# A change to a kernel

A Trainium2 kernel in Tile for eight cores. Each change is traced through the code before it is run; then its result is given, and at the end why.

## The inputs

From the reference program:

~~~python
D_MODEL = 1024
BATCH = 1
SEQ = 256
DEPTH = 2
CTX_LEN = 256
GRID_W = 64
N_MIXERS = 4
ALPHA = (2 * DEPTH) ** 0.25
BETA = (8 * DEPTH) ** -0.25
LN_EPS = 1e-5
ATT_HEADS = 8
ATT_HEAD_DIM = D_MODEL // (2 * ATT_HEADS)
ROPE_THETA = 10000.0
Q_BLOCK = 128
POOL_WINDOWS = (2, 4, 8, 16)
POOL_GROUP = D_MODEL // len(POOL_WINDOWS)
FFT_GROUPS = 4
FFT_GROUP = D_MODEL // FFT_GROUPS
HY_BANDS = 16
HY_EMB = 2 * HY_BANDS + 1
HY_FILTER_HIDDEN = 64
HY_TARGET = 1e-2
HY_FAST = 0.3
HY_SLOW = 1.5
N_EXPERTS = 16
N_GROUPS = 4
EXPERTS_PER_GROUP = N_EXPERTS // N_GROUPS
TOP_K = 2
D_EXPERT = 1024
MOE_BLOCK = 256
kernel_name = "hybrid_diffusion_interleaved_moe_trunk"
~~~

The reference program's inputs, by name, type and shape, before any split over the cores:

~~~text
x: bfloat16 [1, 256, 1024]
c: bfloat16 [1, 1024]
ctx: bfloat16 [1, 256, 1024]
c_ctx: bfloat16 [1024]
mod_w: bfloat16 [2, 1024, 6144]
mod_b: bfloat16 [2, 6144]
ln_g: bfloat16 [2, 2, 1024]
ln_b: bfloat16 [2, 2, 1024]
attn_wqkv: bfloat16 [1, 1024, 3072]
attn_wo: bfloat16 [1, 1024, 1024]
attn_lam: bfloat16 [1, 4, 64]
attn_subln: bfloat16 [1, 128]
pool_w: bfloat16 [1, 4, 256, 256]
pool_scale: bfloat16 [1, 1024]
fnet_w: bfloat16 [0, 1024, 1024]
fnet_b: bfloat16 [0, 1024]
hy_win: bfloat16 [0, 1024, 3072]
hy_bin: bfloat16 [0, 3072]
hy_conv_w: bfloat16 [0, 3, 3072]
hy_conv_b: bfloat16 [0, 3072]
hy_f1: bfloat16 [0, 33, 64]
hy_fb1: bfloat16 [0, 64]
hy_f2: bfloat16 [0, 64, 64]
hy_fb2: bfloat16 [0, 64]
hy_f3: bfloat16 [0, 64, 2048]
hy_freq: bfloat16 [0, 64]
hy_skip: bfloat16 [0, 1024]
hy_wo: bfloat16 [0, 1024, 1024]
hy_bo: bfloat16 [0, 1024]
router_w: bfloat16 [1024, 16]
router_b: bfloat16 [16]
moe_wg: bfloat16 [2, 16, 1024, 1024]
moe_wu: bfloat16 [2, 16, 1024, 1024]
moe_wd: bfloat16 [2, 16, 1024, 1024]
~~~

## The kernel

This version passes the check below.

~~~python
import math
import numpy as np
import ml_dtypes
from concourse import mybir
import concourse.bass as bass
S8 = ("core_a", "core_b", "hbm")
GROUPS = [list(range(8))]
BF = mybir.dt.bfloat16
F32 = mybir.dt.float32
ALU = mybir.AluOpType
ACTF = mybir.ActivationFunctionType
AX = mybir.AxisListType
C = 128
ALPHA = 4 ** 0.25
EPS = 1e-5
LAM_INIT = 0.8 - 0.6 * math.exp(0.0)
def input_shard_spec():
    return {
        "c": (None, S8),
        "c_ctx": (S8,),
        "mod_w": (None, S8, None),
        "attn_wo": (None, S8, None),
        "moe_wg": (None, S8, None, None),
        "moe_wu": (None, S8, None, None),
        "moe_wd": (None, S8, None, None),
    }
def _tables():
    bf = ml_dtypes.bfloat16
    t = np.arange(256)
    half = 32
    inv = 10000.0 ** (-np.arange(0, half, 2, dtype=np.float32) / half)
    ar = (t // 64).astype(np.float32)[:, None] * inv
    ac = (t % 64).astype(np.float32)[:, None] * inv
    ang = np.concatenate([ar, ar, ac, ac], axis=-1)
    cos = np.cos(ang).T
    sin = np.sin(ang).T
    rope = np.concatenate([np.tile(cos, (2, 1)), np.tile(sin, (2, 1))], axis=1)
    perm = np.zeros((128, 128), np.float32)
    for m in range(128):
        b = m % 32
        if b < 16:
            perm[m + 16, m] = -1.0
        else:
            perm[m - 16, m] = 1.0
    ident = np.eye(128, dtype=np.float32)
    tri = (np.arange(128)[:, None] < np.arange(128)[None, :])
    p = np.arange(128)
    tok = [32 * (p // 16) + 16 * i + p % 16 for i in range(2)]
    order = lambda a, b: a < b
    iota = np.tile(np.arange(128, dtype=np.float32), (128, 1))
    consts = np.concatenate([ident, perm, tri.astype(np.float32), iota, rope], axis=1)
    pool = np.zeros((8, 128, 2, 4, 32), np.float32)
    for g, win in enumerate((2, 4, 8, 16)):
        A = np.zeros((256, 256), np.float64)
        for q in range(256):
            lo = min(max(q - win // 2, 0), 256)
            hi = min(max(q - win // 2 + win, 0), 256)
            A[q, lo:hi] += 1.0 / (hi - lo)
            A[q, q] -= 1.0
        for s in range(8):
            for i in range(2):
                pool[s, :, i, g, :] = A[32 * s:32 * s + 32][:, tok[i]].T
    return consts.astype(bf), pool.reshape(8, 128, 256).astype(bf)
def kernel(tc, ins, outs):
    nc = tc.nc
    consts_np, pool_np = _tables()
    consts_d = nc.inline_tensor(consts_np, name="k_consts")
    pool_d = nc.inline_tensor(pool_np, name="k_pool")
    pid = nc.sync.partition_id()
    V, A, G, PE, SP = nc.vector, nc.scalar, nc.gpsimd, nc.tensor, nc.sync
    def exchange(dst, src, **kw):
        with tc.collective(replica_groups=GROUPS, shared_outs=[dst], sems=1) as cc:
            (recv,) = cc.sems
            cc.remote_dma_broadcast_einops(dst, src, remote_sem=recv, **kw)
            cc.wait_inc(recv, 16, acquire=[dst])
    with tc.sbuf_pool(name="sb", bufs=1) as sb, tc.sbuf_pool(name="wp", bufs=32) as wp, tc.psum_pool(name="pp", bufs=8) as pp:
        ea_cm = tc.sbuf_pool(name="ea", bufs=1)
        ea = ea_cm.__enter__()
        cnt = [0]
        def bank(dt=F32):
            cnt[0] += 1
            return pp.tile([128, 512 if dt == F32 else 1024], dt, tag="b", name=f"bk{cnt[0]}")
        pools = [sb]
        def T(shape, dt, name):
            return pools[-1].tile(shape, dt, name=name)
        cT = T([128, 2], BF, "cT")
        A.dma_start(out=cT[:, 0:1], in_=ins["c"].rearrange("o p -> p o"))
        A.dma_start(out=cT[:, 1:2], in_=ins["c_ctx"].rearrange("(p o) -> p o", o=1))
        def load_mod(l, q):
            w = wp.tile([128, 2048], BF, tag="w", name=f"mw{l}{q}")
            SP.dma_start(out=w[:], in_=ins["mod_w"][l][:, 2048 * q:2048 * q + 2048])
            return w
        modw = [[load_mod(0, 0)], []]
        mslice = lambda l, j: modw[l][j // 16][:, 128 * (j % 16):128 * (j % 16) + 128]
        xr = wp.tile([128, 2, 1024], BF, tag="w", name="xr")
        cr = wp.tile([128, 2, 1024], BF, tag="w", name="cr")
        kc = T([128, 1024], BF, "kc")
        A.dma_start(out=kc[:], in_=consts_d[:, :])
        SP.dma_start(out=xr[:], in_=ins["x"][0].rearrange("(i p) d -> p i d", p=128))
        SP.dma_start(out=cr[:], in_=ins["ctx"][0].rearrange("(i p) d -> p i d", p=128))
        rowsA = ea.tile([128, 128], BF, name="rowsA")
        rowsB = ea.tile([41, 128], BF, name="rowsB")
        A.dma_start(out=rowsA[0:96], in_=ins["mod_b"].rearrange("l (s d) -> (l s) d", d=128))
        A.dma_start(out=rowsA[96:128], in_=ins["ln_g"].rearrange("l j (k d) -> (l j k) d", d=128))
        A.dma_start(out=rowsB[0:32], in_=ins["ln_b"].rearrange("l j (k d) -> (l j k) d", d=128))
        A.dma_start(out=rowsB[32:40], in_=ins["pool_scale"].rearrange("o (k d) -> (o k) d", d=128))
        A.dma_start(out=rowsB[40:41], in_=ins["attn_subln"][:, :])
        wqkv = ea.tile([128, 8, 3, 128], BF, name="wqkv")
        for s in range(3):
            SP.dma_start(
                out=wqkv[:, :, s, :],
                in_=ins["attn_wqkv"][0][:, bass.ds(pid * 128 + s * 1024, 128)].rearrange("(k p) f -> p k f", p=128),
            )
        xown = ea.tile([32, 1024], BF, name="xown")
        SP.dma_start(out=xown[:], in_=ins["x"][0][bass.ds(pid * 32, 32), :])
        poolA = T([128, 2, 4, 32], BF, "poolA")
        SP.dma_start(out=poolA[:].rearrange("p a b c -> p (a b c)"), in_=pool_d[bass.ds(pid, 1)].rearrange("o p f -> (o p) f"))
        lamb = ea.tile([128, 256], BF, name="lamb")
        A.dma_start(out=lamb[:], in_=ins["attn_lam"].rearrange("o a b -> o (a b)").broadcast_to([128, 256]))
        rwb = T([128, 8, 16], BF, "rwb")
        A.dma_start(out=rwb[:], in_=ins["router_w"].rearrange("(k p) e -> p k e", p=128))
        rbb = T([1, 16], BF, "rbb")
        A.dma_start(out=rbb[:], in_=ins["router_b"].rearrange("(o e) -> o e", o=1))
        modw[0] += [load_mod(0, 1), load_mod(0, 2)]
        wo = T([128, 1024], BF, "wo")
        SP.dma_start(out=wo[:], in_=ins["attn_wo"][0])
        def load_experts(l):
            res = []
            for e in range(2):
                mats = []
                for m in ("moe_wg", "moe_wu", "moe_wd"):
                    src = ins[m][l, e].rearrange("(k p) f -> p k f", p=128)
                    ch = []
                    for q in range(4):
                        w = wp.tile([128, 2, 1024], BF, tag="w", name=f"w{l}{e}{m}{q}")
                        SP.dma_start(out=w[:], in_=src[:, 2 * q:2 * q + 2, :])
                        ch.append(w)
                    mats.append(ch)
                res.append(mats)
            return res
        W0 = load_experts(0)
        ident = kc[:, 0:128]
        permT = kc[:, 128:256]
        tri = kc[:, 256:384]
        iota = kc[:, 384:512]
        cosT = kc[:, 512:768]
        sinT = kc[:, 768:1024]
        ones = T([128, 128], BF, "ones")
        V.memset(ones[:], 1.0)
        onesD = T([128, 128], BF, "onesD")
        V.memset(onesD[:], 1.0 / 1024)
        mhalf = T([128, 32], F32, "mhalf")
        V.memset(mhalf[:], -0.5)
        ones1 = T([1, 32], F32, "ones1")
        V.memset(ones1[:], 1.0)
        th = T([128, 2], F32, "th")
        A.activation(out=th[:], in_=cT[:], func=ACTF.Tanh, scale=0.5)
        s1 = T([128, 2], F32, "s1")
        V.scalar_tensor_tensor(out=s1[:], in0=th[:], scalar=1.0, in1=cT[:], op0=ALU.add, op1=ALU.mult)
        sc = T([128, 2], BF, "sc")
        V.tensor_scalar(out=sc[:], in0=s1[:], scalar1=0.5, scalar2=None, op0=ALU.mult)
        b = bank()
        for j in range(16):
            PE.matmul(b[:, 2 * j:2 * j + 2], mslice(0, j), sc[:], start=True, stop=True)
        mA = T([128, 32], F32, "mA")
        V.tensor_copy(mA[:], b[:, 0:32])
        mAall = T([128, 8, 32], F32, "mAall")
        exchange(mAall[:], mA[:], repeat="R p f -> S p R f")
        mAs = T([128, 16, 2], F32, "mAs")
        V.tensor_reduce(out=mAs[:].rearrange("p a b -> p (a b)"), in_=mAall[:].rearrange("p r f -> p f r"), axis=AX.X, op=ALU.add)
        constT = T([128, 169], F32, "constT")
        b = bank(BF)
        PE.transpose(b[:, 0:128], rowsA[:], ident)
        PE.transpose(b[:, 128:169], rowsB[:], ident[0:41, 0:41])
        V.tensor_copy(constT[:], b[:, 0:169])
        modb = lambda l: constT[:, l * 48:l * 48 + 48]
        lng = lambda l, j: constT[:, 96 + (l * 2 + j) * 8:96 + (l * 2 + j) * 8 + 8]
        lnb = lambda l, j: constT[:, 128 + (l * 2 + j) * 8:128 + (l * 2 + j) * 8 + 8]
        psc = constT[:, 160:168]
        subln = T([128, 1], F32, "subln")
        V.tensor_scalar(out=subln[:], in0=constT[:, 168:169], scalar1=1.0 - LAM_INIT, scalar2=None, op0=ALU.mult)
        mod1 = T([128, 2, 16], F32, "mod1")
        for v in range(2):
            V.tensor_add(mod1[:, v], mAs[:, :, v], modb(0)[:, 0:16])
            V.tensor_scalar(out=mod1[:, v, 8:16], in0=mod1[:, v, 8:16], scalar1=1.0, scalar2=None, op0=ALU.add)
        xT = ea.tile([128, 8, 512], BF, name="xT")
        for k2 in range(4):
            b = bank(BF)
            for kk in range(2):
                k = 2 * k2 + kk
                for i in range(2):
                    PE.transpose(b[:, kk * 512 + i * 128:kk * 512 + i * 128 + 128], xr[:, i, k * 128:k * 128 + 128], ident)
                    PE.transpose(b[:, kk * 512 + 256 + i * 128:kk * 512 + 256 + i * 128 + 128], cr[:, i, k * 128:k * 128 + 128], ident)
            eng = V.tensor_copy if k2 % 2 == 0 else A.copy
            eng(xT[:, 2 * k2:2 * k2 + 2, :], b[:].rearrange("p (a f) -> p a f", a=2))
        hT = ea.tile([128, 8, 512], BF, name="hT")
        for k in range(8):
            V.tensor_scalar(out=hT[:, k, 0:256], in0=xT[:, k, 0:256], scalar1=mod1[:, 0, 8 + k:9 + k], scalar2=mod1[:, 0, k:k + 1], op0=ALU.mult, op1=ALU.add)
            A.activation(out=hT[:, k, 256:512], in_=xT[:, k, 256:512], func=ACTF.Identity, scale=mod1[:, 1, 8 + k:9 + k], bias=mod1[:, 1, k:k + 1])
        b = bank(BF)
        for k in range(8):
            PE.transpose(b[:, 32 * k:32 * k + 32], xown[:, 128 * k:128 * k + 128], ident[0:32, 0:32])
        xa = T([128, 256], F32, "xa0")
        V.tensor_scalar(out=xa[:], in0=b[:, 0:256], scalar1=ALPHA, scalar2=None, op0=ALU.mult)
        lp = ea.tile([128, 2, 64], F32, name="lp")
        lv = lamb[:].rearrange("p (a b d) -> p a b d", a=2, b=2)
        V.tensor_mul(lp[:], lv[:, :, 0, :], lv[:, :, 1, :])
        ls = T([128, 2], F32, "ls")
        V.tensor_reduce(out=ls[:], in_=lp[:], axis=AX.X, op=ALU.add)
        le = T([128, 2], F32, "le")
        A.activation(out=le[:], in_=ls[:], func=ACTF.Exp)
        nlam = T([128, 1], F32, "nlam")
        V.tensor_sub(nlam[:], le[:, 1:2], le[:, 0:1])
        V.tensor_scalar(out=nlam[:], in0=nlam[:], scalar1=-LAM_INIT, scalar2=None, op0=ALU.add)
        bq = bank()
        bk = bank()
        for k in range(8):
            PE.matmul(bq[:, 0:256], wqkv[:, k, 0, :], hT[:, k, 0:256], start=(k == 0), stop=(k == 7))
        for k in range(8):
            PE.matmul(bk[:], wqkv[:, k, 1, :], hT[:, k, :], start=(k == 0), stop=(k == 7))
        qk = ea.tile([128, 512], BF, name="qk")
        A.copy(qk[:, 0:256], bq[:, 0:256])
        A.copy(qk[:, 256:512], bk[:, 0:256])
        kr = ea.tile([128, 512], BF, name="kr")
        qr = ea.tile([128, 256], BF, name="qr")
        A.copy(kr[:, 256:512], bk[:, 256:512])
        br = bank()
        PE.matmul(br[:, 0:256], permT, qk[:, 0:256], start=True, stop=True)
        PE.matmul(br[:, 256:512], permT, qk[:, 256:512], start=True, stop=True)
        t1 = ea.tile([128, 2, 256], F32, name="t1")
        t2 = ea.tile([128, 2, 256], F32, name="t2")
        V.tensor_mul(t1[:, 0], bq[:, 0:256], cosT)
        V.tensor_mul(t1[:, 1], bk[:, 0:256], cosT)
        V.tensor_mul(t2[:, 0], br[:, 0:256], sinT)
        V.tensor_mul(t2[:, 1], br[:, 256:512], sinT)
        G.tensor_add(qr[:], t1[:, 0], t2[:, 0])
        V.tensor_add(kr[:, 0:256], t1[:, 1], t2[:, 1])
        bv = bank()
        for kt in range(4):
            for k in range(8):
                PE.matmul(bv[:, 128 * kt:128 * kt + 128], hT[:, k, 128 * kt:128 * kt + 128], wqkv[:, k, 2, :], start=(k == 0), stop=(k == 7))
        vs = ea.tile([128, 512], BF, name="vs")
        A.copy(vs[:], bv[:])
        pr = ea.tile([128, 2, 2, 512], BF, name="pr")
        dg = ea.tile([128, 2, 2, 128], BF, name="dg")
        st = ea.tile([128, 4, 4], F32, name="st")
        for i in range(2):
            for n in range(2):
                u = 2 * i + n
                bs = bank()
                PE.matmul(bs[:], qr[64 * n:64 * n + 64, 128 * i:128 * i + 128], kr[64 * n:64 * n + 64, :], start=True, stop=True)
                V.reduce_max(out=st[:, u, 0:1], in_=bs[:], axis=AX.X)
                V.tensor_scalar(out=st[:, u, 1:2], in0=st[:, u, 0:1], scalar1=-0.125, scalar2=None, op0=ALU.mult)
                A.activation(out=pr[:, i, n], in_=bs[:], func=ACTF.Exp, scale=0.125, bias=st[:, u, 1:2], accum_out=st[:, u, 2:3])
                V.reciprocal(st[:, u, 3:4], st[:, u, 2:3])
                if n == 1:
                    V.tensor_mul(st[:, u, 3:4], st[:, u, 3:4], nlam[:])
                V.tensor_scalar(out=dg[:, i, n], in0=ident, scalar1=st[:, u, 3:4], scalar2=None, op0=ALU.mult)
        aT = ea.tile([128, 4, 256], BF, name="aT")
        for k2 in range(2):
            b = bank()
            for kk in range(2):
                kt = 2 * k2 + kk
                for i in range(2):
                    for n in range(2):
                        PE.matmul(b[:, kk * 256 + i * 128:kk * 256 + i * 128 + 128], pr[:, i, n, 128 * kt:128 * kt + 128], dg[:, i, n], start=(n == 0), stop=(n == 1))
            (V.tensor_copy if k2 == 0 else A.copy)(aT[:, 2 * k2:2 * k2 + 2, :], b[:].rearrange("p (a f) -> p a f", a=2))
        bo = bank()
        for i in range(2):
            for kt in range(4):
                PE.matmul(bo[:, 128 * i:128 * i + 128], aT[:, kt, 128 * i:128 * i + 128], vs[:, 128 * kt:128 * kt + 128], start=(kt == 0), stop=(kt == 3))
        osq = ea.tile([128, 128], F32, name="osq")
        rs = T([128, 2], F32, "rs")
        on = ea.tile([128, 2, 128], BF, name="on")
        for i in range(2):
            A.activation(out=osq[:], in_=bo[:, 128 * i:128 * i + 128], func=ACTF.Square, accum_out=rs[:, i:i + 1])
        rs2 = T([128, 2], F32, "rs2")
        V.tensor_scalar(out=rs2[:], in0=rs[:], scalar1=1.0 / 128, scalar2=EPS, op0=ALU.mult, op1=ALU.add)
        rs3 = T([128, 2], F32, "rs3")
        G.tensor_tensor(out=rs3[:], in0=rs2[:], in1=mhalf[:, 0:2], op=ALU.pow)
        b = bank(BF)
        for i in range(2):
            V.tensor_scalar(out=on[:, i], in0=bo[:, 128 * i:128 * i + 128], scalar1=rs3[:, i:i + 1], scalar2=None, op0=ALU.mult)
            PE.transpose(b[:, 128 * i:128 * i + 128], on[:, i], ident)
        oT = T([128, 256], BF, "oT")
        V.tensor_scalar(out=oT[:], in0=b[:, 0:256], scalar1=subln[:], scalar2=None, op0=ALU.mult)
        ea_cm.__exit__(None, None, None)
        la_cm = tc.tile_pool(name="la", bufs=1, reuse_waits="tile")
        la = la_cm.__enter__()
        mB = T([128, 80], F32, "mB")
        b = bank()
        for j in range(32):
            PE.matmul(b[:, j:j + 1], mslice(0, 16 + j), sc[:, 0:1], start=True, stop=True)
        V.tensor_copy(mB[:, 0:32], b[:, 0:32])
        mBall = T([128, 8, 32], F32, "mBall")
        exchange(mBall[:], mB[:, 0:32], repeat="R p f -> S p R f")
        M0 = T([128, 48], F32, "M0")
        V.tensor_reduce(out=M0[:, 16:48], in_=mBall[:].rearrange("p r f -> p f r"), axis=AX.X, op=ALU.add)
        V.tensor_add(M0[:, 16:48], M0[:, 16:48], modb(0)[:, 16:48])
        abuf = T([128, 8, 8, 32], BF, "abuf")
        arecv = T([128, 8, 256], BF, "arecv")
        def send_partial(banks):
            for q, bb in enumerate(banks):
                eng = V.tensor_copy if q % 2 == 0 else A.copy
                eng(abuf[:, :, 2 * q:2 * q + 2, :].rearrange("p s k t -> p k s t"), bb[:].rearrange("p (k s t) -> p k s t", k=2, s=8))
            exchange(arecv[:], abuf[:].rearrange("p s k t -> p s (k t)"), rearrange="R p S f -> S p R f")
            b = bank()
            for r in range(8):
                PE.matmul(b[:, 0:256], ident, arecv[:, r, :], start=(r == 0), stop=(r == 7))
            return b
        def bc(v):
            return v.unsqueeze(2).to_broadcast([128, 8, 32])
        def small(name, op):
            t = T([128, 8], F32, name)
            op(t[:])
            return t
        def r8(ap):
            return ap.rearrange("p (k t) -> p k t", k=8)
        lncnt = [0]
        def layer_norm(by, gate, xa_in):
            n = lncnt[0]
            lncnt[0] += 1
            yg = sb.tile([128, 256], F32, name=f"yg{n}", tag="yg")
            V.tensor_mul(r8(yg[:]), r8(by[:, 0:256]), bc(gate[:]))
            u = sb.tile([128, 256], F32, name=f"u{n}", tag="u")
            V.tensor_add(u[:], yg[:], xa_in[:])
            ub = sb.tile([128, 2, 256], BF, name=f"ub{n}", tag="ub")
            V.tensor_copy(ub[:, 0], u[:])
            A.activation(out=ub[:, 1], in_=u[:], func=ACTF.Square)
            b = bank()
            for k in range(8):
                PE.matmul(b[:, 0:64].rearrange("p (a t) -> p a t", a=2), onesD[:], ub[:, :, 32 * k:32 * k + 32], start=(k == 0), stop=(k == 7))
            mu = sb.tile([128, 64], F32, name=f"mu{n}", tag="mu")
            V.tensor_copy(mu[:], b[:, 0:64])
            var = sb.tile([128, 32], F32, name=f"var{n}", tag="var")
            V.tensor_mul(var[:], mu[:, 0:32], mu[:, 0:32])
            V.tensor_sub(var[:], mu[:, 32:64], var[:])
            V.tensor_scalar(out=var[:], in0=var[:], scalar1=0.0, scalar2=EPS, op0=ALU.max, op1=ALU.add)
            rstd = sb.tile([128, 32], F32, name=f"rstd{n}", tag="rstd")
            G.tensor_tensor(out=rstd[:], in0=var[:], in1=mhalf[:], op=ALU.pow)
            xc = sb.tile([128, 256], F32, name=f"xc{n}", tag="xc")
            bt = lambda ap: ap.unsqueeze(1).to_broadcast([128, 8, 32])
            V.tensor_sub(r8(xc[:]), r8(u[:]), bt(mu[:, 0:32]))
            xn = sb.tile([128, 256], F32, name=f"xn{n}", tag="xn")
            V.tensor_mul(r8(xn[:]), r8(xc[:]), bt(rstd[:]))
            return xn
        def affine(xn, g, b_, dt, name, eng=None):
            eng = eng or V
            t = sb.tile([128, 256], F32, name=name + "_t", tag="aff_t" + ("v" if eng is V else "g"))
            eng.tensor_mul(r8(t[:]), r8(xn[:]), bc(g))
            o = T([128, 256], dt, name)
            eng.tensor_add(r8(o[:]), r8(t[:]), bc(b_))
            return o
        def rows_allgather(hf, name):
            hb = la.tile([128, 256], BF, name=name + "_hb", tag="hb")
            A.copy(hb[:], hf[:])
            b = bank(BF)
            for k in range(8):
                PE.transpose(b[0:32, 128 * k:128 * k + 128], hb[:, 32 * k:32 * k + 32], ident)
            hr = la.tile([32, 1024], BF, name=name + "_hr", tag="hr")
            V.tensor_copy(hr[:, 0:512], b[0:32, 0:512])
            A.copy(hr[:, 512:1024], b[0:32, 512:1024])
            ha = la.tile([128, 2, 1024], BF, name=name + "_ha", tag="ha")
            exchange(ha[:], hr[:], repeat="R (i t) f -> S (R t) i f", sizes={"t": 16})
            return ha
        rwf = T([128, 8, 16], F32, "rwf")
        G.tensor_copy(rwf[:], rwb[:])
        rbf = T([1, 16], F32, "rbf")
        G.tensor_copy(rbf[:], rbb[:])
        def moe(l, h2, W):
            nm = f"m{l}"
            rt = lambda shape, dt, name: la.tile(shape, dt, name=nm + name, tag="mo_" + name)
            b = bank()
            for k in range(8):
                PE.matmul(b[0:32, 0:16], h2[:, 32 * k:32 * k + 32], rwf[:, k, :], start=(k == 0), stop=False)
            PE.matmul(b[0:32, 0:16], ones1[:], rbf[:], start=False, stop=True)
            ha = rows_allgather(h2, nm)
            mx = rt([32, 1], F32, "mx")
            V.reduce_max(out=mx[:], in_=b[0:32, 0:16], axis=AX.X, negate=True)
            ee = rt([32, 4, 4], F32, "ee")
            A.activation(out=ee[:].rearrange("p a b -> p (a b)"), in_=b[0:32, 0:16], func=ACTF.Exp, bias=mx[:])
            m1 = rt([32, 4], F32, "m1")
            V.tensor_reduce(out=m1[:], in_=ee[:], axis=AX.X, op=ALU.max)
            eq = rt([32, 4, 4], F32, "eq")
            b4 = lambda ap: ap.unsqueeze(2).to_broadcast([32, 4, 4])
            V.tensor_tensor(out=eq[:], in0=ee[:], in1=b4(m1[:]), op=ALU.is_lt)
            V.tensor_mul(eq[:], eq[:], ee[:])
            m2 = rt([32, 4], F32, "m2")
            V.tensor_reduce(out=m2[:], in_=eq[:], axis=AX.X, op=ALU.max)
            gs = rt([32, 4], F32, "gs")
            V.tensor_add(gs[:], m1[:], m2[:])
            gm = rt([32, 1], F32, "gm")
            V.reduce_max(out=gm[:], in_=gs[:], axis=AX.X)
            gsel = rt([32, 4], F32, "gsel")
            V.tensor_scalar(out=gsel[:], in0=gs[:], scalar1=gm[:], scalar2=None, op0=ALU.is_ge)
            gr = rt([32, 1], F32, "gr")
            V.reciprocal(gr[:], gm[:])
            V.tensor_scalar(out=gsel[:], in0=gsel[:], scalar1=gr[:], scalar2=None, op0=ALU.mult)
            V.tensor_tensor(out=eq[:], in0=ee[:], in1=b4(m2[:]), op=ALU.is_ge)
            V.tensor_mul(eq[:], eq[:], ee[:])
            wt = rt([32, 16], F32, "wt")
            V.tensor_mul(wt[:].rearrange("p (a b) -> p a b", a=4), eq[:], b4(gsel[:]))
            wr = rt([128, 2, 2], F32, "wr")
            exchange(wr[:], wt[:], rearrange="R (i t) (S e) -> S (R t) i e", sizes={"t": 16})
            mk = rt([128, 2, 2], BF, "mk")
            V.tensor_scalar(out=mk[:], in0=wr[:], scalar1=0.0, scalar2=None, op0=ALU.is_gt)
            wrb = rt([128, 2, 2], BF, "wrb")
            G.tensor_copy(wrb[:], wr[:])
            off = rt([128, 2, 2], F32, "off")
            V.tensor_scalar(out=off[:], in0=mk[:], scalar1=-1000.0, scalar2=1000.0, op0=ALU.mult, op1=ALU.add)
            bp = bank()
            PE.matmul(bp[:, 0:2], tri, mk[:, 0], start=True, stop=True)
            PE.matmul(bp[:, 2:4], ones[:], mk[:, 0], start=True, stop=False)
            PE.matmul(bp[:, 2:4], tri, mk[:, 1], start=False, stop=True)
            pos = rt([128, 4], F32, "pos")
            V.tensor_add(pos[:], bp[:, 0:4], off[:].rearrange("p a b -> p (a b)"))
            oh = rt([128, 2, 2, C], BF, "oh")
            for i in range(2):
                for e in range(2):
                    V.tensor_scalar(out=oh[:, i, e], in0=iota[:, 0:C], scalar1=pos[:, 2 * i + e:2 * i + e + 1], scalar2=None, op0=ALU.is_equal)
            xe = rt([128, 8, 2 * C], BF, "xe")
            for k2 in range(4):
                b = bank()
                for kk in range(2):
                    k = 2 * k2 + kk
                    for i in range(2):
                        PE.matmul(b[:, kk * 256:kk * 256 + 2 * C], ha[:, i, 128 * k:128 * k + 128], oh[:, i].rearrange("p e c -> p (e c)"), start=(i == 0), stop=(i == 1))
                (V.tensor_copy if k2 % 2 == 0 else A.copy)(xe[:, 2 * k2:2 * k2 + 2, :], b[:].rearrange("p (a f) -> p a f", a=2)[:, :, 0:2 * C])
            bw = bank()
            for e in range(2):
                for i in range(2):
                    PE.matmul(bw[0:C, e:e + 1], oh[:, i, e], wrb[:, i, e:e + 1], start=(i == 0), stop=(i == 1))
            ws = rt([C, 2], F32, "ws")
            V.tensor_scalar(out=ws[:], in0=bw[0:C, 0:2], scalar1=0.5, scalar2=None, op0=ALU.mult)
            bt = bank(BF)
            for e in range(2):
                for i in range(2):
                    PE.transpose(bt[0:C, (2 * e + i) * 128:(2 * e + i) * 128 + 128], oh[:, i, e], ident)
            ohT = rt([C, 2, 8, 2, 16], BF, "ohT")
            for e in range(2):
                V.tensor_copy(ohT[:, e].rearrange("p r i t -> p i r t"), bt[0:C, e * 256:e * 256 + 256].rearrange("p (i r t) -> p i r t", i=2, r=8))
            yes = []
            for e in range(2):
                wg, wu, wd = W[e]
                hx = la.tile([128, 8, C], BF, name=f"{nm}hx{e}", tag="mo_hx", bufs=2)
                for jh in range(2):
                    bg = bank()
                    bu = bank()
                    for w, bb in ((wg, bg), (wu, bu)):
                        for j in range(4):
                            fj = (jh * 4 + j) * 128
                            for k in range(8):
                                PE.matmul(bb[:, C * j:C * j + C], w[k // 2][:, k % 2, fj:fj + 128], xe[:, k, e * C:e * C + C], start=(k == 0), stop=(k == 7))
                    tt = la.tile([128, 4 * C], F32, name=f"{nm}tt{e}{jh}", tag="mo_tt")
                    A.activation(out=tt[:], in_=bg[:, 0:4 * C], func=ACTF.Tanh, scale=0.5)
                    V.scalar_tensor_tensor(out=tt[:], in0=tt[:], scalar=1.0, in1=bg[:, 0:4 * C], op0=ALU.add, op1=ALU.mult)
                    V.tensor_mul(hx[:, 4 * jh:4 * jh + 4, :].rearrange("p a c -> p (a c)"), tt[:], bu[:, 0:4 * C])
                ye = la.tile([C, 1024], BF, name=f"{nm}ye{e}", tag="mo_ye", bufs=2)
                by = [bank(), bank()]
                for h in range(2):
                    for j in range(8):
                        PE.matmul(by[h][0:C, :], hx[:, j, :], wd[j // 2][:, j % 2, 512 * h:512 * h + 512], start=(j == 0), stop=(j == 7))
                V.tensor_scalar(out=ye[:, 0:512], in0=by[0][0:C, :], scalar1=ws[:, e:e + 1], scalar2=None, op0=ALU.mult)
                A.activation(out=ye[:, 512:1024], in_=by[1][0:C, :], func=ACTF.Copy, scale=ws[:, e:e + 1])
                yes.append(ye)
            banks = []
            for k2 in range(4):
                b = bank()
                for kk in range(2):
                    k = 2 * k2 + kk
                    for e in range(2):
                        PE.matmul(b[:, 256 * kk:256 * kk + 256], yes[e][:, 128 * k:128 * k + 128], ohT[:, e].rearrange("p r i t -> p (r i t)"), start=(e == 0), stop=(e == 1))
                banks.append(b)
            return send_partial(banks)
        banks = []
        for k2 in range(4):
            b = bank()
            for kk in range(2):
                k = 2 * k2 + kk
                PE.matmul(b[:, 256 * kk:256 * kk + 256], wo[:, 128 * k:128 * k + 128], oT[:], start=True, stop=True)
            banks.append(b)
        by = send_partial(banks)
        def coef(l, j, M, seg_sh, seg_sc, nm):
            s = small(nm + "s", lambda o: G.tensor_scalar(out=o, in0=M[:, 8 * seg_sc:8 * seg_sc + 8], scalar1=1.0, scalar2=None, op0=ALU.add))
            a = small(nm + "a", lambda o: G.tensor_mul(o, lng(l, j), s[:]))
            t = small(nm + "t", lambda o: G.tensor_mul(o, lnb(l, j), s[:]))
            bb = small(nm + "b", lambda o: G.tensor_add(o, t[:], M[:, 8 * seg_sh:8 * seg_sh + 8]))
            return a, bb
        def coefres(l, j, nm):
            a = small(nm + "ra", lambda o: G.tensor_scalar(out=o, in0=lng(l, j), scalar1=ALPHA, scalar2=None, op0=ALU.mult))
            bb = small(nm + "rb", lambda o: G.tensor_scalar(out=o, in0=lnb(l, j), scalar1=ALPHA, scalar2=None, op0=ALU.mult))
            return a, bb
        def gate1(M, seg, nm):
            return small(nm, lambda o: G.tensor_scalar(out=o, in0=M[:, 8 * seg:8 * seg + 8], scalar1=1.0, scalar2=None, op0=ALU.add))
        g01 = gate1(M0, 2, "g01")
        a01, b01 = coef(0, 0, M0, 3, 4, "c01")
        ra01, rb01 = coefres(0, 0, "c01")
        xn = layer_norm(by, g01, xa)
        h2 = affine(xn, a01[:], b01[:], F32, "h2_0")
        xa = affine(xn, ra01[:], rb01[:], F32, "xa1", G)
        modw[1] = [load_mod(1, q) for q in range(3)]
        poolw = wp.tile([128, 4, 2, 256], BF, tag="w", name="poolw")
        SP.dma_start(out=poolw[:], in_=ins["pool_w"][0].rearrange("g (h p) e -> p g h e", p=128))
        by = moe(0, h2, W0)
        W1 = load_experts(1)
        b = bank()
        for j in range(48):
            PE.matmul(b[:, j:j + 1], mslice(1, j), sc[:, 0:1], start=True, stop=True)
        mC = T([128, 48], F32, "mC")
        V.tensor_copy(mC[:], b[:, 0:48])
        mCall = T([128, 8, 48], F32, "mCall")
        exchange(mCall[:], mC[:], repeat="R p f -> S p R f")
        M1 = T([128, 48], F32, "M1")
        V.tensor_reduce(out=M1[:], in_=mCall[:].rearrange("p r f -> p f r"), axis=AX.X, op=ALU.add)
        V.tensor_add(M1[:], M1[:], modb(1))
        g02 = gate1(M0, 5, "g02")
        a02, b02 = coef(0, 1, M1, 0, 1, "c02")
        ra02, rb02 = coefres(0, 1, "c02")
        xn = layer_norm(by, g02, xa)
        hl = affine(xn, a02[:], b02[:], F32, "hl")
        xa = affine(xn, ra02[:], rb02[:], F32, "xa2", G)
        ha = rows_allgather(hl, "pl")
        b = bank()
        for k in range(8):
            for i in range(2):
                PE.matmul(b[:, 32 * k:32 * k + 32], ha[:, i, 128 * k:128 * k + 128], poolA[:, i, k // 2, :], start=(i == 0), stop=(i == 1))
        pT = T([128, 8, 32], BF, "pT")
        V.tensor_copy(pT[:].rearrange("p k t -> p (k t)"), b[:, 0:256])
        by = bank()
        for g in range(4):
            for eh in range(2):
                for dh in range(2):
                    PE.matmul(by[:, 32 * (2 * g + eh):32 * (2 * g + eh) + 32], poolw[:, g, dh, 128 * eh:128 * eh + 128], pT[:, 2 * g + dh, :], start=(dh == 0), stop=(dh == 1))
        g11 = gate1(M1, 2, "g11")
        g11p = small("g11p", lambda o: G.tensor_mul(o, g11[:], psc))
        a11, b11 = coef(1, 0, M1, 3, 4, "c11")
        ra11, rb11 = coefres(1, 0, "c11")
        xn = layer_norm(by, g11p, xa)
        h2 = affine(xn, a11[:], b11[:], F32, "h2_1")
        xa = affine(xn, ra11[:], rb11[:], F32, "xa3", G)
        by = moe(1, h2, W1)
        g12 = gate1(M1, 5, "g12")
        xn = layer_norm(by, g12, xa)
        xo = affine(xn, lng(1, 1), lnb(1, 1), BF, "xo")
        b = bank(BF)
        for c4 in range(4):
            for h in range(2):
                PE.transpose(b[32 * c4:32 * c4 + 32, 128 * h:128 * h + 128], xo[:, 32 * (2 * c4 + h):32 * (2 * c4 + h) + 32], ident, tile_position=(0, 32 * c4))
        orow = T([128, 256], BF, "orow")
        V.tensor_copy(orow[:], b[:, 0:256])
        oall = la.tile([128, 8, 256], BF, name="oall")
        exchange(oall[:], orow[:], repeat="R p f -> S p R f")
        for c4 in range(4):
            (SP if c4 % 2 == 0 else A).dma_start(
                out=outs[0][0].rearrange("(r t) f -> t r f", t=32)[:, :, 256 * c4:256 * c4 + 256],
                in_=oall[32 * c4:32 * c4 + 32])
        la_cm.__exit__(None, None, None)
~~~

## The check

Each version is built for the chip and then run in the instruction-level simulator with its race detector on. The run must end, and the outputs must be finite and agree with the reference within bounds. A version can fail by a data race, a semaphore race, a deadlock, NaN or inf, wrong values, a read of memory that it has not written, or a refusal by the build. The simulator fills memory that was never written with NaN and refuses most reads of bytes that still belong to an earlier tile. Tile gives a tile its slot at its first write; tiles of one tag take their slots in the order in which the code first writes them, while other ready work may be reordered; a deadlock over slots is found when the kernel is built.

## Change 1, to the kernel above

~~~diff
--- before.py
+++ after.py
@@ -11,6 +11,7 @@
 ACTF = mybir.ActivationFunctionType
 AX = mybir.AxisListType
 C = 128
+DEPTH = 3
 ALPHA = 4 ** 0.25
 EPS = 1e-5
 LAM_INIT = 0.8 - 0.6 * math.exp(0.0)
@@ -68,12 +69,15 @@
     pool_d = nc.inline_tensor(pool_np, name="k_pool")
     pid = nc.sync.partition_id()
     V, A, G, PE, SP = nc.vector, nc.scalar, nc.gpsimd, nc.tensor, nc.sync
+    cc_box = []
+    nsem = [0]
     def exchange(dst, src, **kw):
-        with tc.collective(replica_groups=GROUPS, shared_outs=[dst], sems=1) as cc:
-            (recv,) = cc.sems
-            cc.remote_dma_broadcast_einops(dst, src, remote_sem=recv, **kw)
-            cc.wait_inc(recv, 16, acquire=[dst])
-    with tc.sbuf_pool(name="sb", bufs=1) as sb, tc.sbuf_pool(name="wp", bufs=32) as wp, tc.psum_pool(name="pp", bufs=8) as pp:
+        cc = cc_box[0]
+        recv = cc.sems[nsem[0]]
+        nsem[0] += 1
+        cc.remote_dma_broadcast_einops(dst, src, remote_sem=recv, **kw)
+        cc.wait_inc(recv, 16, acquire=[dst])
+    with tc.sbuf_pool(name="sb", bufs=1) as sb, tc.sbuf_pool(name="wp", bufs=30) as wp, tc.psum_pool(name="pp", bufs=8) as pp:
         ea_cm = tc.sbuf_pool(name="ea", bufs=1)
         ea = ea_cm.__enter__()
         cnt = [0]
@@ -83,12 +87,28 @@
         pools = [sb]
         def T(shape, dt, name):
             return pools[-1].tile(shape, dt, name=name)
+        mAall = T([128, 8, 32], F32, "mAall")
+        mBall = T([128, 8, 32], F32, "mBall")
+        mCall = T([128, 8, 48], F32, "mCall")
+        arecv = T([128, 8, 256], BF, "arecv")
+        ha = T([128, 2, 1024], BF, "ha")
+        wrs = [T([128, 2, 2], F32, f"wr{l}") for l in range(2)]
+        oall = T([128, 8, 256], BF, "oall")
+        cc_cm = tc.collective(replica_groups=GROUPS, shared_outs=[mAall[:], mBall[:], mCall[:], arecv[:], ha[:], wrs[0][:], wrs[1][:], oall[:]], sems=12)
+        cc_box.append(cc_cm.__enter__())
         cT = T([128, 2], BF, "cT")
         A.dma_start(out=cT[:, 0:1], in_=ins["c"].rearrange("o p -> p o"))
         A.dma_start(out=cT[:, 1:2], in_=ins["c_ctx"].rearrange("(p o) -> p o", o=1))
+        bulk = []
+        def bulk_dma(out, in_):
+            d = SP.dma_start(out=out, in_=in_)
+            if len(bulk) >= DEPTH:
+                tc.add_manual_dep(d.ins, bulk[-DEPTH].ins.name, mybir.DependencyInfo(mybir.DependencyClass.Sync, mybir.DependencyReason.DATA), reason="bounded DMA queue")
+            bulk.append(d)
         def load_mod(l, q):
             w = wp.tile([128, 2048], BF, tag="w", name=f"mw{l}{q}")
-            SP.dma_start(out=w[:], in_=ins["mod_w"][l][:, 2048 * q:2048 * q + 2048])
+            for h in range(2):
+                bulk_dma(w[:, 1024 * h:1024 * h + 1024], ins["mod_w"][l][:, 2048 * q + 1024 * h:2048 * q + 1024 * h + 1024])
             return w
         modw = [[load_mod(0, 0)], []]
         mslice = lambda l, j: modw[l][j // 16][:, 128 * (j % 16):128 * (j % 16) + 128]
@@ -133,7 +153,8 @@
                     ch = []
                     for q in range(4):
                         w = wp.tile([128, 2, 1024], BF, tag="w", name=f"w{l}{e}{m}{q}")
-                        SP.dma_start(out=w[:], in_=src[:, 2 * q:2 * q + 2, :])
+                        for h in range(2):
+                            bulk_dma(w[:, h, :], src[:, 2 * q + h, :])
                         ch.append(w)
                     mats.append(ch)
                 res.append(mats)
@@ -164,7 +185,6 @@
             PE.matmul(b[:, 2 * j:2 * j + 2], mslice(0, j), sc[:], start=True, stop=True)
         mA = T([128, 32], F32, "mA")
         V.tensor_copy(mA[:], b[:, 0:32])
-        mAall = T([128, 8, 32], F32, "mAall")
         exchange(mAall[:], mA[:], repeat="R p f -> S p R f")
         mAs = T([128, 16, 2], F32, "mAs")
         V.tensor_reduce(out=mAs[:].rearrange("p a b -> p (a b)"), in_=mAall[:].rearrange("p r f -> p f r"), axis=AX.X, op=ALU.add)
@@ -292,13 +312,11 @@
         for j in range(32):
             PE.matmul(b[:, j:j + 1], mslice(0, 16 + j), sc[:, 0:1], start=True, stop=True)
         V.tensor_copy(mB[:, 0:32], b[:, 0:32])
-        mBall = T([128, 8, 32], F32, "mBall")
         exchange(mBall[:], mB[:, 0:32], repeat="R p f -> S p R f")
         M0 = T([128, 48], F32, "M0")
         V.tensor_reduce(out=M0[:, 16:48], in_=mBall[:].rearrange("p r f -> p f r"), axis=AX.X, op=ALU.add)
         V.tensor_add(M0[:, 16:48], M0[:, 16:48], modb(0)[:, 16:48])
         abuf = T([128, 8, 8, 32], BF, "abuf")
-        arecv = T([128, 8, 256], BF, "arecv")
         def send_partial(banks):
             for q, bb in enumerate(banks):
                 eng = V.tensor_copy if q % 2 == 0 else A.copy
@@ -360,7 +378,6 @@
             hr = la.tile([32, 1024], BF, name=name + "_hr", tag="hr")
             V.tensor_copy(hr[:, 0:512], b[0:32, 0:512])
             A.copy(hr[:, 512:1024], b[0:32, 512:1024])
-            ha = la.tile([128, 2, 1024], BF, name=name + "_ha", tag="ha")
             exchange(ha[:], hr[:], repeat="R (i t) f -> S (R t) i f", sizes={"t": 16})
             return ha
         rwf = T([128, 8, 16], F32, "rwf")
@@ -400,7 +417,7 @@
             V.tensor_mul(eq[:], eq[:], ee[:])
             wt = rt([32, 16], F32, "wt")
             V.tensor_mul(wt[:].rearrange("p (a b) -> p a b", a=4), eq[:], b4(gsel[:]))
-            wr = rt([128, 2, 2], F32, "wr")
+            wr = wrs[l]
             exchange(wr[:], wt[:], rearrange="R (i t) (S e) -> S (R t) i e", sizes={"t": 16})
             mk = rt([128, 2, 2], BF, "mk")
             V.tensor_scalar(out=mk[:], in0=wr[:], scalar1=0.0, scalar2=None, op0=ALU.is_gt)
@@ -500,7 +517,7 @@
         xa = affine(xn, ra01[:], rb01[:], F32, "xa1", G)
         modw[1] = [load_mod(1, q) for q in range(3)]
         poolw = wp.tile([128, 4, 2, 256], BF, tag="w", name="poolw")
-        SP.dma_start(out=poolw[:], in_=ins["pool_w"][0].rearrange("g (h p) e -> p g h e", p=128))
+        bulk_dma(poolw[:], ins["pool_w"][0].rearrange("g (h p) e -> p g h e", p=128))
         by = moe(0, h2, W0)
         W1 = load_experts(1)
         b = bank()
@@ -508,7 +525,6 @@
             PE.matmul(b[:, j:j + 1], mslice(1, j), sc[:, 0:1], start=True, stop=True)
         mC = T([128, 48], F32, "mC")
         V.tensor_copy(mC[:], b[:, 0:48])
-        mCall = T([128, 8, 48], F32, "mCall")
         exchange(mCall[:], mC[:], repeat="R p f -> S p R f")
         M1 = T([128, 48], F32, "M1")
         V.tensor_reduce(out=M1[:], in_=mCall[:].rearrange("p r f -> p f r"), axis=AX.X, op=ALU.add)
@@ -548,10 +564,10 @@
                 PE.transpose(b[32 * c4:32 * c4 + 32, 128 * h:128 * h + 128], xo[:, 32 * (2 * c4 + h):32 * (2 * c4 + h) + 32], ident, tile_position=(0, 32 * c4))
         orow = T([128, 256], BF, "orow")
         V.tensor_copy(orow[:], b[:, 0:256])
-        oall = la.tile([128, 8, 256], BF, name="oall")
         exchange(oall[:], orow[:], repeat="R p f -> S p R f")
         for c4 in range(4):
             (SP if c4 % 2 == 0 else A).dma_start(
                 out=outs[0][0].rearrange("(r t) f -> t r f", t=32)[:, :, 256 * c4:256 * c4 + 256],
                 in_=oall[32 * c4:32 * c4 + 32])
+        cc_cm.__exit__(None, None, None)
         la_cm.__exit__(None, None, None)
~~~

### Trace

1. The hunks in order.
 - `DEPTH = 3` is a new module name.
 - `exchange` no longer opens a collective per call. It takes `cc_box[0]` and the next of `cc.sems`.
 - `wp` goes from 32 to 30 slots.
 - `mAall`, `mBall`, `mCall`, `arecv`, `ha`, `wrs[0..1]` and `oall` are created up front in `sb`, and one collective with `sems=12` names them.
 - `bulk_dma` adds a Sync edge to the third-last bulk DMA. `load_mod` and `load_experts` split into halves; `poolw` uses it too.
 - The old local tiles are removed, `ha`, `oall` and `wr` leaving `la`.
 - `cc_cm.__exit__` comes at the end.

2. Semaphore count. Calls in order:
 - 0 mA, 1 mB, 2 attention partial
 - 3 `ha` (moe 0), 4 `wr`, 5 partial
 - 6 mC, 7 `ha` (pool), 8 `ha` (moe 1), 9 `wr`, 10 partial, 11 `oall`

 That makes twelve, and the last index is 11 of 12. Each semaphore is waited on once, for 16, by `cc.wait_inc(recv, 16, acquire=[dst])`. No semaphore carries two exchanges, so increments of one exchange cannot meet another's wait.

3. Space in bytes per partition, with small tiles rounded up to 32.
 - `sb`: shared outs 15936 (1024+1024+1536+4096+4096+64+4096). Early constants 5696. `th` to `oT` 2944. `mB`, `M0`, `abuf` 4608. Layer norm 5632. Affine temporaries 2048 and outputs 6656. `rwf` and `rbf` 576. 23 small tiles 736. `mC`, `M1`, `pT`, `orow` 1408. Sum 46240.
 - `wp`: 30 × 4096 = 122880.
 - `ea`: 42048, larger than `la`, which reuses that space and shrinks.
 - Total 211168, against about 208 KiB. Net growth is 64 bytes, since 8192 left `wp` and 8256 came to `sb`. It fits.

4. Does `wp` with 30 slots deadlock? First writes go mw00, xr, cr, mw01, mw02, then 24 expert tiles: 29 slots. mw10 takes the 30th. mw11, mw12 and poolw take slots of mw00, xr and cr, whose readers (mA matmuls, transposes) precede in the data flow. W1's first two tiles take mw01 and mw02, and the other 22 take W0 tiles, released as moe 0's matmuls finish. None of those readers waits for a W1 load. No cycle.

5. Do the bulk edges point backwards only? `bulk[-DEPTH]` at the fourth call is the first DMA, at the fifth the second, and at the last the one three earlier. Every edge goes from a later DMA to an earlier one on the same SP stream. The halves `w[:, 1024 * h:...]` and `w[:, h, :]` each cover 1024 columns, so together they write the whole tile, and `src[:, 2 * q + h, :]` matches the chunk layout read by `w[k // 2][:, k % 2, ...]`. Values are unchanged.

6. What went with the removed `with tc.collective(...)`? Each exchange used to have its own collective with `shared_outs=[dst]`, whose ready signals peers wait for before writing. Now one collective is entered near the start, before any destination has been used. The printed lines in `exchange` hold only the broadcast and the wait on arrival; none tells peers that `dst` is free again. Destinations written once (`mAall`, `mBall`, `mCall`, `oall`, each `wr`) need no second permission. `arecv` and `ha` are written three times each. The inside of the broadcast call is not printed.

7. `arecv`, exchanges 2, 5 and 10. Can core Y send exchange 5 while core X still reads exchange 2's data? X reads in the eight `PE.matmul(b[:, 0:256], ident, arecv[:, r, :], ...)`. Their sum feeds X's layer norm, `h2`, and X's send in exchange 3. Y's partial needs `ha` from every core, so Y waits on a message X sent after its reads. The pair is ordered through exchange 3. Exchange 10 follows 5 through exchange 7 in the same way (`by`, layer norm, `hl`, `hr`).

8. `ha`, exchange 3 then 7. X reads it in the `xe` matmuls of moe 0; those feed X's partial in exchange 5. Y's `hl` needs exchange 5 from all cores. Ordered.

9. `ha`, exchange 7 then 8. X reads exchange 7's data in `PE.matmul(b[:, 32 * k:32 * k + 32], ha[:, i, ...], poolA[...])`, k = 0, i = 0 through k = 7, i = 1. Y's next send is in `rows_allgather(h2, nm)` of `moe(1, h2, W1)`. What does Y need first?
 - Its own pool matmuls, `by`, layer norm and `h2`. These need exchange 7 to have arrived at Y.
 - X's contribution to exchange 7 left X before X read its own `ha`, and indeed before X's own wait for exchange 7.
 - Between the two sends there is no other exchange: `by` comes from `pT` and `poolw` locally, the router matmul is local, and `wr` (9) follows exchange 8.
 - Could exchange 6 order it? Its send carries `mC`, made from `modw[1]` and `sc` alone, independent of the pool reads.

 No printed line makes Y wait for X's pool reads.

10. The consequence. Y's broadcast writes 16 partitions of X's `ha` (rows `R t` of Y) with moe 1's `h2`, while X may still be reading, or waiting for a third core's rows of exchange 7. Distinct semaphores do not help, since they count arrival only. X's own local tracking orders X's instructions, not a peer's writes. The Trainium skill says engines run in parallel and only semaphores synchronise them; here none leads from X's PE reads to Y's remote write.

11. `oall` and the exit. `oall` is written once, and the output DMAs read it after the wait. The output DMAs precede `cc_cm.__exit__`. The `ea` exit falls inside the open collective; how the builder treats that nesting is not printed.

12. Weighing. Semaphore count, space, slots and `arecv` close. The pool-to-moe reuse of `ha` does not close: two successive all-gathers target one buffer with no return signal between them. A race detector that follows order through semaphores should report the remote write against the pool matmul reads, whatever the timing. The remaining doubt is an unseen per-call ready signal inside the broadcast. The forecast is a data race on `ha` in exchange 8.

Verdict before the run: it fails with a data race (chance of passing: 22 in 100).

### Result

The version failed with a data race.

~~~text
concourse.bass_interp.WorkerRaceCondition: Worker process crashed during simulation: 1 (exit code 1), 2 (exit code 1), 3 (exit code 1), 4 (exit code 1), 5 (exit code 1), 6 (exit code 1), 7 (exit code 1), 8 (exit code 1)
Worker 1 raised bass_rust.RaceCondition: Multi-core race on ha_112: prior op issued by core 0, current op issued by core 6 (detected on core 0)
WRITE(ha_112) without proper synchronization with prior op READ(ha_112) which is core 0 PE instruction #1220, but this WRITE is only synchronized with core 0 PE instructions through #1219.
Prior Instruction I-2856 :  PE Ldweights wait:S[DMAHOSTGEN0_88]>=48 in=[dt.bfloat16@ha_112_set:[[2048, 128], [1, 128]]] tile_size=(128, 128) tile_position=(0, 0)  layer=timed_kernel
Current Instruction I-1419 :  PL RemoteDMABroadcastHostgenTriggerAnt wait:S[Activation_88]>=46 out=[dt.bfloat16@ha_112_set:[[2048, 128], [1, 2048]]] in=[dt.bfloat16@m1_hr_1416_set:[[1024, 32], [1, 1024]]] contiguous_bytes=2048 remote_sem=109 remote_sem_name=collective_8_88 local_sem_update=SyncUpdate(sync_type='semaphore', id=126, ant_name='DMAHOSTGEN1_88', update_mode='sem-add-imm', update_value=16, update_reg=None) src_stride_d=0 src_stride_i=4194304 src_stride_j=262144 dst_stride_s=4194304 dst_stride_i=2048 dst_stride_j=262144 dim_i=2 dim_j=16 dst_shared=False cce=0 cce_dtype=0 replica_grou [cut]
Prior Instruction Traceback:
File "kernel.py", line 542, in kernel
PE.matmul(b[:, 32 * k:32 * k + 32], ha[:, i, 128 * k:128 * k + 128], poolA[:, i, k // 2, :], start=(i == 0), stop=(i == 1))
Current Instruction Traceback:
File "kernel.py", line 557, in kernel
by = moe(1, h2, W1)
File "kernel.py", line 394, in moe
ha = rows_allgather(h2, nm)
~~~

## Trying a fix

Steps 9 and 10 found this. Core 6's moe(1, h2, W1) send from m1_hr_1416_set writes ha_112, while core 0's pool matmul weight load, PE instruction #1220, reads it; the write is synchronized only through #1219. The current instruction is cut.

~~~diff
--- before.py
+++ after.py
@@ -78,5 +78,5 @@
         cc.remote_dma_broadcast_einops(dst, src, remote_sem=recv, **kw)
         cc.wait_inc(recv, 16, acquire=[dst])
-    with tc.sbuf_pool(name="sb", bufs=1) as sb, tc.sbuf_pool(name="wp", bufs=30) as wp, tc.psum_pool(name="pp", bufs=8) as pp:
+    with tc.sbuf_pool(name="sb", bufs=1) as sb, tc.sbuf_pool(name="wp", bufs=29) as wp, tc.psum_pool(name="pp", bufs=8) as pp:
         ea_cm = tc.sbuf_pool(name="ea", bufs=1)
         ea = ea_cm.__enter__()
@@ -92,8 +92,9 @@
         mCall = T([128, 8, 48], F32, "mCall")
         arecv = T([128, 8, 256], BF, "arecv")
-        ha = T([128, 2, 1024], BF, "ha")
+        hm = T([128, 2, 1024], BF, "hm")
+        hp = T([128, 2, 1024], BF, "hp")
         wrs = [T([128, 2, 2], F32, f"wr{l}") for l in range(2)]
         oall = T([128, 8, 256], BF, "oall")
-        cc_cm = tc.collective(replica_groups=GROUPS, shared_outs=[mAall[:], mBall[:], mCall[:], arecv[:], ha[:], wrs[0][:], wrs[1][:], oall[:]], sems=12)
+        cc_cm = tc.collective(replica_groups=GROUPS, shared_outs=[mAall[:], mBall[:], mCall[:], arecv[:], hm[:], hp[:], wrs[0][:], wrs[1][:], oall[:]], sems=12)
         cc_box.append(cc_cm.__enter__())
         cT = T([128, 2], BF, "cT")
@@ -379,6 +380,7 @@
             V.tensor_copy(hr[:, 0:512], b[0:32, 0:512])
             A.copy(hr[:, 512:1024], b[0:32, 512:1024])
-            exchange(ha[:], hr[:], repeat="R (i t) f -> S (R t) i f", sizes={"t": 16})
-            return ha
+            dst = hp if name == "pl" else hm
+            exchange(dst[:], hr[:], repeat="R (i t) f -> S (R t) i f", sizes={"t": 16})
+            return dst
         rwf = T([128, 8, 16], F32, "rwf")
         G.tensor_copy(rwf[:], rwb[:])
~~~

The pool gather alone writes hp. Exchange 8 reuses hm from exchange 3, whose reads precede each core's send in exchange 5, which every core needs before exchange 8. The new 4096 bytes replace one wp slot, so the total stays 211168. The first 29 weight-tag tiles fill the slots and the other 28 reuse drained ones. A later fault in exchanges 9 to 11 or at the collective's exit could still show, but arecv, wrs and oall close on paper. Chance of passing: 84 in 100.

The patched version passed the check.

The run confirms that exchange 8 into `hm` is ordered behind moe 0's reads, that 29 slots build, and that no second fault was hidden; the patched version was not run on a chip. The patch cures the fault. It gives up one `wp` slot: `mw10` now waits for `mw00`'s readers. Receiving the pool rows in `oall`, also 4096 bytes and rewritten only in exchange 11, would likely spare that; it is untested.

## Why change 1 failed

The deciding rule, that a remote write must be ordered behind the receiver's reads, comes from the message. `cc.wait_inc(recv, 16, acquire=[dst])` executes nothing; it makes a core's own later accesses wait for arrival. In the first kernel each exchange opened its own `tc.collective(... shared_outs=[dst] ...)`, whose entry stood between reads and the next push. No version was run on a chip, but no signal would hold the write back there either: it could replace rows of `ha` that a slower core has yet to read for the pool.

The trace in hindsight. The forecast was right, by the real cause. Step 9 decided it, by finding no exchange between the pool gather and the send in `moe(1, h2, W1)`. Steps 2, 3 and 8 hold as well: twelve exchanges for `sems=12`, a total of 211168 bytes against about 208 KiB, and moe 0's reads ordered ahead through exchange 5.

Steps 6, 11 and 12 left lines unseen. The failed run settles the doubt in step 12: no signal inside the broadcast call orders the pair. The nesting doubt in step 11 is eased, since the patched version keeps the nesting and passes. It also keeps the single `arecv`, which agrees with step 7.

To carry over. When per-exchange collectives are merged into one, check for each receive buffer written more than once that each receiver's reads are ordered before a sender's next push into it, by a message sent after those reads that reaches the sender directly or through other cores, or by a new ready signal; a wait on arrival does not supply that.
